# A change to a kernel

A Trainium2 kernel in raw Bass. Each change is traced through the code before it is run; then its result is given, and at the end why.

## The inputs

From the reference program:

~~~python
D_MODEL = 1024
BATCH = 1
SEQ = 1024
DEPTH = 1
D_MIX = D_MODEL
S5_WIDTH = D_MIX // 2
S5_GROUP = 16
S5_GROUPS = S5_WIDTH // S5_GROUP
S5_STATE = 64
S5_MAX_RE = -1e-4
DN_HEADS = 4
DN_HEAD_DIM = 128
DN_WIDTH = DN_HEADS * DN_HEAD_DIM
DN_CONV = 5
DN_CHUNK = 64
IN_COLS = S5_WIDTH + 4 * DN_WIDTH + 4 * DN_HEADS
N_EXPERT_GROUPS = 4
EXPERTS_PER_GROUP = 8
N_EXPERTS = N_EXPERT_GROUPS * EXPERTS_PER_GROUP
TOP_K = 2
D_EXPERT = 512
MOE_BLOCK = 128
NORM_EPS = 1e-6
kernel_name = 'hybrid_s5_gdn_hier_moe_encoder'
~~~

The reference program's inputs, by name, type and shape:

~~~text
x: float32 [1, 1024, 1024]
norm_mix: float32 [1, 1024]
w_in: float32 [1, 1024, 2576]
s5_lam_re: float32 [1, 2, 32, 64]
s5_lam_im: float32 [1, 2, 32, 64]
s5_log_dt: float32 [1, 2, 32]
s5_b_re: float32 [1, 2, 32, 64, 16]
s5_b_im: float32 [1, 2, 32, 64, 16]
s5_c_re: float32 [1, 2, 32, 16, 64]
s5_c_im: float32 [1, 2, 32, 16, 64]
s5_d: float32 [1, 512]
s5_w_glu: float32 [1, 512, 512]
s5_b_glu: float32 [1, 512]
gdn_conv_w: float32 [1, 5, 1536]
gdn_a_log: float32 [1, 2, 4]
gdn_dt_bias: float32 [1, 2, 4]
gdn_norm_w: float32 [1, 128]
w_out: float32 [1, 1024, 1024]
norm_ffn: float32 [1, 1024]
router_w_group: float32 [1, 1024, 4]
router_b_group: float32 [1, 4]
router_w_expert: float32 [1, 4, 1024, 8]
router_b_expert: float32 [1, 4, 8]
expert_w_gate: float32 [1, 32, 1024, 512]
expert_w_up: float32 [1, 32, 1024, 512]
expert_w_down: float32 [1, 32, 512, 1024]
norm_final: float32 [1024]
~~~

## The kernel

This version passes the check below. Parts that the changes do not touch are left out, as marked.

~~~python
from contextlib import ExitStack, contextmanager
import math
import concourse.bass as bass
from concourse import mybir
F32 = mybir.dt.float32
F32R = mybir.dt.float32r
I32 = mybir.dt.int32
U32 = mybir.dt.uint32
ALU = mybir.AluOpType
ACT = mybir.ActivationFunctionType
AX = mybir.AxisListType
P = 128
D = 1024
L = 1024
KT = D // P
TT = L // P
H = 4
# ... lines 18 to 36 left out
class Steps:
    def __init__(self, eng, sem):
        self.eng, self.sem, self.n = eng, sem, 0
    def __call__(self, ins):
        self.n += 1
        ins.then_inc(self.sem, 1)
# ... lines 43 to 49 left out
    def sb(self, name, shape, dt=F32, side="left"):
        return self.stack.enter_context(self.nc.sbuf_tensor(name, shape, dt, side=side))
# ... lines 52 to 98 left out
def in_projection(nc, core, c, a, out, tb, y_dram, filled, s5_dram, g_dram, z_dram):
    kv, qT, kT, rho = (out[n] for n in ("kv", "qT", "kT", "rho"))
# ... lines 101 to 112 left out
    split = core.sb("w_split", [P, 2, 2, KT * P], F32R)
    xs = out["x_rows"]
    rows = [q_rows, kv[:, 0:TT], kv[:, TT:2 * TT]]
    early = out["w_pieces"][:]
    split_flat = split[:].rearrange("p s w n -> p (s w n)")
# ... lines 118 to 128 left out
    bank = [tr_ps[:, n // 2, n % 2, :] for n in range(4)]
    names = ("made par_ld cw_ld x_sq x_ms x_rt x_h x_tr h_hi h_lo w_hi w_lo step z_eaten projected projected_out "
             "cw_turned cw_out convolved silu turned rows_out squared summed qk_ss qk_rt scaled back back_out").split()
    S = {n: core.sem("pj_" + n) for n in names}
# ... lines 133 to 148 left out
    t5 = s5_tables(core, c, a, s5, q_flat, kv[:].rearrange("p a n -> p (a n)"), signed[:],
                   [raw[:, 512 * n:512 * n + 512] for n in range(4)], sq[:], tr_ps, s5_dram)
    def piece(n):
# ... lines 152 to 158 left out
        return split[:, (n - CONV + 1) % 2]
# ... lines 160 to 173 left out
    with nc.Block() as block:
# ... lines 175 to 311 left out
        def _(act):
            def hi_rows(half):
                for n in range(KT * half, KT * half + KT):
                    k = n % KT
                    act.wait_ge(S["x_tr"], n + 1)
                    act.activation(hT[0][:, k, half * 512:half * 512 + 512], bank[n % 4], ACT.Copy,
                                   scale=normw[:, k:k + 1]).then_inc(S["h_hi"], 1)
            def hi_weights(n):
# ... lines 320 to 335 left out
                act.activation(piece(n)[:, 0], raw_piece(n), ACT.Copy).then_inc(S["w_hi"], 1)
            def z_out(t):
# ... lines 338 to 342 left out
                act.activation(out["ab"][:, t, :], mm_ps[:, t % 2, 1, DW - ZH:ZH], ACT.Copy
# ... lines 344 to 346 left out
            def u_out(t):
                act.wait_ge(S["projected"], TT + t + 1)
                act.activation(uS[:, :, t * GC:(t + 1) * GC],
                               mm_ps[:, t % 2, 0, :].rearrange("p (g q) -> p g q", q=GC), ACT.Copy
# ... lines 351 to 368 left out
            act.activation(cw[:].rearrange("p a n -> p (a n)"), bank[3][:, 0:60], ACT.Copy).then_inc(S["cw_out"], 1)
# ... lines 370 to 404 left out
            def rows_out(j):
# ... lines 406 to 412 left out
                act.activation(rows[j // 4][:, :, (j % 4) * P:(j % 4 + 1) * P],
                               tr_ps[:, 0].rearrange("p a (t n) -> p (a t) n", n=P), ACT.Copy
                               ).then_inc(S["rows_out"], 1)
            def back_out(i):
# ... lines 417 to 419 left out
                act.activation((qT, kT)[i // 4][:, i % 4, :], tr_ps[:, 1].rearrange("p a n -> p (a n)"), ACT.Copy
# ... lines 421 to 423 left out
            for j in range(NJ):
# ... lines 425 to 431 left out
                act.activation(convin[:, j % 2, 2:2 + L], mm_ps[:, j % 2].rearrange("p a n -> p (a n)"),
                               ACT.Copy).then_inc(S["projected_out"], 1)
# ... lines 434 to 458 left out
        def _(dve):
# ... lines 460 to 515 left out
            for j in range(NJ):
# ... lines 517 to 521 left out
                for tap in range(1, 5):
                    step.done()
                    ins = dve.scalar_tensor_tensor(out=acc[:, j % 2, :], in0=src[:, tap:tap + L],
                                                   scalar=cw[:, tap, j:j + 1], in1=acc[:, j % 2, :],
                                                   op0=ALU.mult, op1=ALU.add)
                    if tap < 4:
                        step(ins)
                ins.then_inc(S["convolved"], 1)
# ... lines 530 to 560 left out
def persistent(low, core):
    return {
# ... lines 563 to 567 left out
        "kv": core.sb("kv_rows", [P, 2 * TT, DW]),
# ... lines 569 to 578 left out
        self.c, self.a, self.tb, self.bank, self.g_dram = c, a, tb, bank, g_dram
# ... lines 580 to 599 left out
        step(dve.tensor_scalar(t1[:], t1[:], 0.0, None, ALU.max))
        step.done()
        step(dve.tensor_tensor(t1[:], t1[:], self.t2[:], ALU.add))
        step.done()
        step(dve.scalar_tensor_tensor(out=self.tb["g"][:], in0=t1[:], scalar=-1.0,
                                      in1=par[:, 1:2, :].broadcast_to([P, TT, 8]),
                                      op0=ALU.mult, op1=ALU.mult))
    def totals(self, dve):
        tb, step, bank = self.tb, self.step, self.bank
        dve.wait_ge(self.m, 1)
        step(dve.tensor_copy(tb["G"][:, :, 0:4], bank[:, 0:32].rearrange("p (t h) -> p t h", h=4)))
        step(dve.tensor_copy(tb["G"][:, :, 4:8], bank[:, 32:64].rearrange("p (t h) -> p t h", h=4)))
        step(dve.tensor_copy(self.t2[:], bank[:, 64:128].rearrange("p (t h) -> p t h", h=8)))
        step(dve.tensor_copy(self.gT[:], bank[0:8 * TT, P:3 * P].rearrange("p (d n) -> p d n", d=2)))
        step.done()
        step(dve.tensor_tensor(self.t3[:], self.t2[:], tb["G"][:], ALU.subtract))
        dve.wait_ge(self.s, 6)
        step(dve.tensor_scalar(tb["nbeta"][:], tb["beta"][:], -1.0, None, ALU.mult))
        step.done()
        step(dve.tensor_tensor(tb["nbetaG"][:], tb["nbeta"][:], tb["eG"][:], ALU.mult))
    def spill(self, sp):
        sp.wait_ge(self.v, 8)
        for d in range(2):
            sp.dma_start(self.g_dram[d].rearrange("t h n -> (t h) n"), self.gT[:, d]).then_inc(self.rows_out, 16)
        sp.wait_ge(self.rows_out, 32)
    def softplus(self, act):
        t1, t2, par, s = self.t1, self.t2, self.par, self.s
        act.wait_ge(self.v, 1)
        act.activation(t2[:], t1[:], ACT.Abs).then_inc(s, 1)
        act.wait_ge(s, 1)
        act.activation(t2[:], t2[:], ACT.Exp, scale=-1.0).then_inc(s, 1)
        act.wait_ge(s, 2)
        act.activation(t2[:], t2[:], ACT.Ln, bias=1.0).then_inc(s, 1)
        act.activation(par[:, 1, :], par[:, 1, :], ACT.Exp).then_inc(s, 1)
        act.activation(self.tb["beta"][:], self.xb, ACT.Sigmoid).then_inc(s, 1)
    def factors(self, act):
        tb, s = self.tb, self.s
        act.wait_ge(self.v, 9)
        act.activation(tb["eG"][:], tb["G"][:], ACT.Exp).then_inc(s, 1)
        act.activation(tb["eTot"][:], self.t2[:], ACT.Exp)
        act.activation(tb["kdec"][:], self.t3[:], ACT.Exp).then_inc(s, 1)
    def sums(self, pe):
        g = self.tb["g"]
        pe.wait_ge(self.v, 4)
        for d in range(2):
            pe.matmul(self.bank[:, 32 * d:32 * d + 32], self.c["upto"][d][:], g[:, :, 4 * d:4 * d + 4],
                      start=True, stop=True)
        pe.matmul(self.bank[:, 64:128], self.c["ones"][:], g[:].rearrange("p t h -> p (t h)"),
                  start=True, stop=True)
        for d in range(2):
            mm = pe.matmul(self.bank[0:8 * TT, P + P * d:2 * P + P * d], g[:].rearrange("p t h -> p (t h)"),
                           self.c["upto"][d][:], start=True, stop=True)
        mm.then_inc(self.m, 1)
def gate_tables(core):
    return {n: core.sb("tab_" + n, [P, TT, 8]) for n in ("g", "G", "beta", "eG", "eTot", "kdec", "nbeta", "nbetaG")}
def delta_schedule():
    steps = [("decay", 0), ("kk", 0), ("decay", 1), ("alev4", 0), ("alev5", 0), ("mask", 0), ("kk", 1), ("kq", 0),
             ("base", 0), ("spread_tt", 0), ("spread_t", 0)]
    for t in range(TT + 1):
        steps += [("z4", t), ("alev4", t + 1), ("read_k", t - 1), ("vb", t), ("d4", t), ("base", t + 1),
                  ("turn4", t), ("read_q", t - 1), ("z5", t), ("solve", t - 1), ("decay", t + 2), ("d5", t),
                  ("attend", t - 1), ("mask", t + 1), ("alev5", t + 1), ("turn5", t), ("add_o", t - 1),
                  ("new_state", t - 1), ("z6", t), ("kk", t + 2), ("kq", t + 1), ("d6", t),
                  ("spread_tt", t + 1), ("spread_t", t + 1)]
    for name, at in steps:
        if 0 <= at < TT and (name, at) != ("new_state", TT - 1):
            for d in range(1 if name == "base" else 2):
                yield name, at, d
def delta_net(nc, core, c, a, out, tb, o_sum, a_dram, x_dram, g_dram):
    qT, kT, kv = out["qT"], out["kT"], out["kv"]
    def buf(name, n=1):
        return [core.sb(f"{name}{d}", [P, n, H, P]) for d in range(2)]
    e_b, ab_b, as_b, at_b, tt_b = buf("decay", 2), buf("amat", 2), buf("alev", 2), buf("attn", 2), buf("TT", 2)
    t16_b, tt16_b, t_b, z_b = buf("T16"), buf("TT16"), buf("T"), buf("zc")
    vb_b, r_b, vn_b, vd_b, tmp_b, s_b = buf("vb"), buf("resid"), buf("vnew"), buf("vdec"), buf("otmp"), buf("state")
    tc_b = [core.sb(f"T16_cols{d}", [P, 2, H, 16]) for d in range(2)]
    NB = 2 * H * 8
    blk = core.sb("blocks", [NB, 272])
    blk_b = core.sb("blocks_b", [NB, 256])
    inv = core.sb("blocks_inv", [NB, 272])
# ... lines 680 to 691 stand in the diff
    def chunk(t, d):
        return t if d == 0 else TT - 1 - t
    def cols(t, d):
        ch = chunk(t, d)
        return slice(ch * P, ch * P + P)
    def per_head(table, t, d):
        return table[:, chunk(t, d), 4 * d:4 * d + 4].rearrange("p (h o) -> p h o", o=1).broadcast_to([P, H, P])
    def head_col(name, t, d, h):
        return tb[name][:, chunk(t, d), 4 * d + h:4 * d + h + 1]
    def rows(which, t, d):
        return kv[:, which * TT + chunk(t, d), :].rearrange("p (h n) -> p h n", h=H)
    def over_heads(m):
        return m.rearrange("p (o n) -> p o n", o=1).broadcast_to([P, H, P])
    HALF = (slice(0, 64), slice(64, 128))
    def early(d):
        return HALF[d]
    def late(d):
        return HALF[1 - d]
    def blocks8(x):
        return x[:].rearrange("p (u n) -> p u n", u=2)[:, :, 0:128].rearrange("p u (c j) -> p u c j", j=16)
    def block16(x):
        return x[:, 0:256].rearrange("p (c j) -> p c j", j=16)
    with nc.Block() as block:
        @block.sync
        def _(sp):
            def load_decay(t, d):
                if t >= 2:
                    sp.wait_ge(S["masked"][d], t - 1)
                    sp.wait_ge(S["amat"][d], t - 1)
                src = g_dram[d, chunk(t, d), 4 * d:4 * d + 4].rearrange("h n -> (h n)").partition_broadcast(P)
                sp.dma_start(e_b[d][:, t % 2].rearrange("p h n -> p (h n)"), src).then_inc(gb_ld[d][t % 2], 16)
            def store_amat(t):
                for d in range(2):
                    sp.wait_ge(S["amat"][d], t + 1)
                    sp.dma_start(a_dram[t, d][0:P * H * P].rearrange("(p n) -> p n", p=P),
                                 ab_b[d][:, t % 2].rearrange("p h n -> p (h n)")).then_inc(S["a_out"][d], 16)
            def load_blocks(t):
                for d in range(2):
                    sp.wait_ge(S["a_out"][d], 16 * (t + 1))
                    diag = a_dram[t, d].rearrange("(b n) -> b n", b=8)[:, 0:16 * H * P].rearrange(
                        "b (r m) -> b r m", m=H * P)
                    to = (blk, blk_b)[d]
                    for h in range(H):
                        at = 32 * d + 8 * h
                        sp.dma_start(to[at:at + 8, 0:256].rearrange("b (r j) -> b r j", j=16),
                                     diag[:, :, h * P:h * P + 16]).then_inc(S["blk_ld"][d], 16)
            def inverses(t):
                sp.wait_ge(based, t + 1)
                for d in range(2):
                    lanes = slice(32 * d, 32 * d + 32)
                    sp.dma_start(x_dram[t, 1 - d, d], inv[lanes, 0:256]).then_inc(x_out, 16)
                    sp.dma_start(x_dram[t, d, d], inv_t[lanes, :]).then_inc(x_out, 16)
                sp.wait_ge(x_out, 64 * (t + 1))
                for d in range(2):
                    if t:
                        sp.wait_ge(S["t16"][d], t)
                        sp.wait_ge(S["tt16"][d], t)
                    for w in (1, 0):
                        sp.dma_start(tc_b[d][:, w], x_dram[t, w, d].rearrange(
                            "(h b) (r c) -> (b r) h c", h=H, c=16)).then_inc(S["tc_ld"][d], 16)
            for t in range(2):
                for d in range(2):
                    load_decay(t, d)
            store_amat(0)
            load_blocks(0)
            store_amat(1)
            inverses(0)
            load_blocks(1)
            for t in range(TT):
                if t + 2 < TT:
                    for d in range(2):
                        load_decay(t + 2, d)
                if t + 1 < TT:
                    inverses(t + 1)
                if t + 2 < TT:
                    store_amat(t + 2)
                    load_blocks(t + 2)
        @block.tensor
        def _(pe):
            def wait(name, d, n):
                if n > 0:
                    pe.wait_ge(S[name][d], n)
            def heads(dst, lhs, rhs):
                for h in range(H):
                    mm = pe.matmul(dst[:, h, :], lhs(h), rhs(h), start=True, stop=True)
# ... lines 777 to 788 stand in the diff
                    wait("zc", d, 3 * t)
                    wait("alev", d, 2 * t + 1)
                    wait("tt16", d, t + 1)
                    heads(X[d], lambda h: as_b[d][:, 0, h, :], lambda h: tt16_b[d][:, 0, h, :]).then_inc(S["z"][d], 1)
                elif name == "d4":
                    wait("zc", d, 3 * t + 1)
                    wait("tt6", d, t)
                    wait("t16", d, t + 1)
                    heads(Y[d], lambda h: t16_b[d][:, 0, h, :], lambda h: z_b[d][:, 0, h, :]).then_inc(S["dd"][d], 1)
                elif name in ("turn4", "turn5"):
                    wait("tt", d, 2 * t + (1 if name == "turn4" else 2))
                    for h in range(H):
                        mm = pe.transpose(X[d][:, h, :], tt_b[d][:, b, h, :], c["ident"][:])
                    mm.then_inc(S["t"][d], 1)
                elif name == "z5":
                    wait("alev", d, 2 * t + 2)
                    wait("t_out", d, 2 * t + 1)
                    heads(X[d], lambda h: as_b[d][:, 1, h, :], lambda h: tt_b[d][:, b, h, :]).then_inc(S["z"][d], 1)
                elif name == "d5":
                    wait("zc", d, 3 * t + 2)
                    heads(Y[d], lambda h: t_b[d][:, 0, h, :], lambda h: z_b[d][:, 0, h, :]).then_inc(S["dd"][d], 1)
                elif name == "z6":
                    wait("t_out", d, 2 * t + 2)
                    wait("amat", d, t + 1)
                    lo, up = late(d), early(d)
                    for h in range(H):
                        mm = pe.matmul(X[d][up, h, 0:64], ab_b[d][lo, b, h, up], tt_b[d][lo, b, h, lo],
                                       start=True, stop=True)
                    mm.then_inc(S["z"][d], 1)
                elif name == "d6":
                    wait("zc", d, 3 * t + 3)
                    up = early(d)
                    for h in range(H):
                        mm = pe.matmul(Y[d][up, h, 0:64], t_b[d][up, 0, h, up], z_b[d][up, 0, h, 0:64],
                                       start=True, stop=True)
# ... lines 824 to 834 stand in the diff
                    wait("r", d, t + 1)
                    heads(V[d], lambda h: tt_b[d][:, b, h, :], lambda h: r_b[d][:, 0, h, :]).then_inc(S["solved"][d], 1)
                elif name == "attend":
                    wait("vdec", d, t + 1)
                    wait("vn", d, t + 1)
                    heads(V[d], lambda h: at_b[d][:, b, h, :], lambda h: vn_b[d][:, 0, h, :]).then_inc(S["av"][d], 1)
                elif name == "new_state":
                    wait("o_part", d, t + 1)
                    heads(O[d], lambda h: rows(0, t, d)[:, h, :], lambda h: vd_b[d][:, 0, h, :]
                          ).then_inc(S["kv"][d], 1)
        @block.vector
        def _(dve):
            def wait(name, d, n):
                if n > 0:
                    dve.wait_ge(S[name][d], n)
            step = Steps(dve, base_step)
            def invert_blocks(t):
                n8, x8, n16, x16 = blocks8(blk), blocks8(inv), block16(blk), block16(inv)
                for d in range(2):
                    wait("blk_ld", d, 64 * (t + 1))
                if t:
                    dve.wait_ge(x_out, 64 * t)
                step(dve.tensor_copy(block16(blk)[32:64], blk_b[32:64].rearrange("p (j r) -> p r j", r=16)))
                for r in range(1, 8):
                    part = prod[:, 0:2 * r * r].rearrange("p (u c j) -> p u c j", u=2, j=r)
                    step.done()
                    step(dve.tensor_tensor(part, x8[:, :, 0:r, 0:r],
                                           n8[:, :, r:r + 1, 0:r].broadcast_to([NB, 2, r, r]), ALU.mult))
                    step.done()
                    step(dve.tensor_reduce(x8[:, :, 0:r, r], part, AX.X, ALU.add))
                cube = prod[:].rearrange("p (c i j) -> p c i j", c=8, j=8)
                mid = half[:].rearrange("p (c i) -> p c i", i=8)
                step.done()
                step(dve.tensor_tensor(cube, x16[:, 0:8, 0:8].rearrange("p c (o j) -> p c o j", o=1
                                                                        ).broadcast_to([NB, 8, 8, 8]),
                                       n16[:, 8:16, 0:8].rearrange("p (o i) j -> p o i j", o=1
                                                                   ).broadcast_to([NB, 8, 8, 8]), ALU.mult))
                step.done()
                step(dve.tensor_reduce(mid, cube, AX.X, ALU.add))
                step.done()
                step(dve.tensor_tensor(cube, mid.rearrange("p c (o i) -> p c o i", o=1).broadcast_to([NB, 8, 8, 8]),
                                       x16[:, 8:16, 8:16].rearrange("p (o i) r -> p o r i", o=1
                                                                    ).broadcast_to([NB, 8, 8, 8]), ALU.mult))
                step.done()
                step(dve.tensor_reduce(x16[:, 0:8, 8:16], cube, AX.X, ALU.add))
                step.done()
                dve.tensor_copy(inv_t[:].rearrange("p (r c) -> p r c", c=16), x16.rearrange("p c r -> p r c")
                                ).then_inc(based, 1)
            step(dve.memset(inv[:], 0.0))
            step.done()
            step(dve.memset(inv[:].rearrange("p (a b) -> p a b", b=17)[:, :, 0:1], 1.0))
            for d in range(2):
                dve.memset(s_b[d][:], 0.0).then_inc(S["state"][d], 1)
# ... lines 888 to 909 stand in the diff
                    wait("solved", d, t - 1)
                    dve.tensor_tensor(tt_b[d][:, b], tt16_b[d][:, 0], Y[d][:], ALU.add).then_inc(S["tt"][d], 1)
                elif name == "d5":
                    wait("dd", d, 3 * t + 2)
                    wait("tt", d, 2 * t + 1)
                    dve.tensor_tensor(tt_b[d][:, b], tt_b[d][:, b], Y[d][:], ALU.add).then_inc(S["tt"][d], 1)
                elif name == "read_k":
                    wait("ks", d, t + 1)
                    wait("vb", d, t + 1)
                    wait("solved", d, t)
                    for h in range(H):
                        ins = dve.scalar_tensor_tensor(out=r_b[d][:, 0, h, :], in0=V[d][:, h, :],
                                                       scalar=head_col("nbetaG", t, d, h), in1=vb_b[d][:, 0, h, :],
                                                       op0=ALU.mult, op1=ALU.add)
                    ins.then_inc(S["r"][d], 1)
                elif name == "attend":
                    wait("av", d, t + 1)
                    wait("o_part", d, t + 1)
                    dst = o_sum[:, ch, :].rearrange("p (h n) -> p h n", h=H) if t < TT // 2 else tmp_b[d][:, 0]
                    dve.tensor_tensor(dst, tmp_b[d][:, 0], V[d][:], ALU.add).then_inc(S["o"][d], 1)
                elif name == "new_state":
                    wait("kv", d, t + 1)
                    wait("state", d, t + 1)
                    for h in range(H):
                        ins = dve.scalar_tensor_tensor(out=s_b[d][:, 0, h, :], in0=s_b[d][:, 0, h, :],
                                                       scalar=head_col("eTot", t, d, h), in1=O[d][:, h, :],
                                                       op0=ALU.mult, op1=ALU.add)
                    ins.then_inc(S["state"][d], 1)
        @block.scalar
        def _(act):
            def wait(name, d, n):
                if n > 0:
                    act.wait_ge(S[name][d], n)
            for name, t, d in delta_schedule():
                b, up = t % 2, early(d)
                if name == "decay":
                    act.wait_ge(gb_ld[d][b], 16 * (t // 2 + 1))
                    for h in range(H):
                        ins = act.activation(e_b[d][:, b, h, :], e_b[d][:, b, h, :], ACT.Abs, scale=-1.0,
                                             bias=head_col("G", t, d, h))
# ... lines 950 to 955 stand in the diff
                    wait("dd", d, n - 1)
                    act.activation(z_b[d][:, 0], X[d][:], ACT.Copy).then_inc(S["zc"][d], 1)
                elif name == "z6":
                    wait("z", d, 3 * t + 3)
                    wait("dd", d, 3 * t + 2)
                    act.activation(z_b[d][up, 0, :, 0:64], X[d][up, :, 0:64], ACT.Copy).then_inc(S["zc"][d], 1)
                elif name == "turn4":
                    wait("t", d, 2 * t + 1)
                    wait("dd", d, 3 * t)
                    act.activation(t_b[d][:, 0], X[d][:], ACT.Copy).then_inc(S["t_out"][d], 1)
                elif name == "turn5":
                    wait("t", d, 2 * t + 2)
                    wait("dd", d, 3 * t + 2)
                    act.activation(t_b[d][up, 0, :, up], X[d][up, :, up], ACT.Copy).then_inc(S["t_out"][d], 1)
                elif name == "d6":
                    wait("dd", d, 3 * t + 3)
                    act.activation(tt_b[d][up, b, :, late(d)], Y[d][up, :, 0:64], ACT.Copy).then_inc(S["tt6"][d], 1)
                elif name == "solve":
                    wait("solved", d, t + 1)
                    wait("av", d, t)
                    act.activation(vn_b[d][:, 0], V[d][:], ACT.Copy).then_inc(S["vn"][d], 1)
                    wait("kv", d, t)
                    for h in range(H):
                        ins = act.activation(vd_b[d][:, 0, h, :], V[d][:, h, :], ACT.Copy,
                                             scale=head_col("kdec", t, d, h))
                    ins.then_inc(S["vdec"][d], 1)
                elif name == "read_q":
                    wait("qs", d, t + 1)
                    wait("o", d, t)
                    wait("o_added", d, t - 4)
                    for h in range(H):
                        ins = act.activation(tmp_b[d][:, 0, h, :], O[d][:, h, :], ACT.Copy,
                                             scale=head_col("eG", t, d, h))
                    ins.then_inc(S["o_part"][d], 1)
        @block.gpsimd
        def _(pool):
            def wait(name, d, n):
                if n > 0:
                    pool.wait_ge(S[name][d], n)
            def level(t, lv, d):
                wait("amat", d, t + 1)
                wait("z", d, 3 * (t - 1) + 1 + lv)
                pool.tensor_tensor(as_b[d][:, lv], ab_b[d][:, t % 2], over_heads(c["level"][d][:, lv, :]),
                                   ALU.mult).then_inc(S["alev"][d], 1)
            def expand(dst, d, w):
                cells = tc_b[d][:, w].rearrange("p h (o c) -> p h o c", o=1).broadcast_to([P, H, 8, 16])
                mask = c["diag16"][:].rearrange("p (o b c) -> p o b c", o=1, c=16).broadcast_to([P, H, 8, 16])
                return pool.tensor_tensor(dst[d][:, 0].rearrange("p h (b c) -> p h b c", c=16), cells, mask, ALU.mult)
            for name, t, d in delta_schedule():
                ch = chunk(t, d)
                if name == "mask":
                    wait("decay", d, t + 1)
                    wait("av", d, t - 1)
                    pool.tensor_tensor(at_b[d][:, t % 2], e_b[d][:, t % 2], over_heads(c["upto"][d][:]), ALU.mult
                                       ).then_inc(S["masked"][d], 1)
                elif name in ("alev4", "alev5"):
                    level(t, 0 if name == "alev4" else 1, d)
                elif name == "vb":
                    wait("r", d, t)
                    pool.tensor_tensor(vb_b[d][:, 0], rows(1, t, d), per_head(tb["beta"], t, d), ALU.mult
                                       ).then_inc(S["vb"][d], 1)
                elif name == "spread_tt":
                    wait("tc_ld", d, 32 * (t + 1))
                    wait("tt", d, 2 * t - 1)
                    wait("z", d, 3 * t - 2)
                    expand(tt16_b, d, 1).then_inc(S["tt16"][d], 1)
                elif name == "spread_t":
                    wait("dd", d, 3 * t - 2)
                    expand(t16_b, d, 0).then_inc(S["t16"][d], 1)
                elif name == "add_o" and t >= TT // 2:
                    wait("o", d, t + 1)
                    wait("o", 1 - d, TT - t)
                    acc = o_sum[:, ch, :].rearrange("p (h n) -> p h n", h=H)
                    pool.tensor_tensor(acc, acc, tmp_b[d][:, 0], ALU.add).then_inc(S["o_added"][d], 1)
COOKED = (("B", 2 * 2 * NP5 * GC), ("C", 2 * 2 * NP5 * GC), ("pw", 2 * (T5 + 1) * 2 * NP5),
          ("npi", (T5 + 1) * 2 * NP5), ("tau", 2 * NP5))
COOKED_COLS = sum(n for _, n in COOKED)
def s5_cooked(flat):
    parts, at = {}, 0
    for name, n in COOKED:
# ... lines 1036 to 1042 left out
class s5_discretised:
# ... lines 1044 to 1090 left out
    def act_part(self, act, part):
        s, lam, DJ = self.s, self.lam, 2 * NP5
        if part == 0:
            act.wait_ge(self.m, 1)
            act.activation(lam.rearrange("p i n -> p (i n)"), self.banks[0][:, 0:3 * DJ], ACT.Copy
# ... lines 1096 to 1105 left out
        elif part == 3:
            C = s5_cooked(self.cooked)["C"]
            act.wait_ge(self.m, 2)
            for i in range(8):
                ri, d, half = i // 4, (i // 2) % 2, i % 2
                dj = NP5 * d + 8 * half
                act.activation(C[:, ri, dj:dj + 8, :], self.banks[1 + i // 4][:, (i % 4) * P:(i % 4 + 1) * P]
                               .rearrange("p (j q) -> p j q", q=GC), ACT.Copy).then_inc(self.ev, 1)
# ... lines 1114 to 1222 left out
class s5_tables:
    HJ = NP5 // 2
    def __init__(self, core, c, a, s5, q_rows, kv, signed, stages, tmp, tr_ps, dram):
        self.core, self.c, self.a, self.s5, self.dram = core, c, a, s5, dram
        self.k5 = s5_cooked(s5.cooked)
        self.q_rows, self.heads, self.k_rows, self.v_rows = q_rows, s5.space, kv[:, 0:4096], kv[:, 4096:8192]
# ... lines 1229 to 1242 left out
        names = ("v ld ramped cleared E_made turned turned_out angles twiddled G_made bd k_mm k_part kernel_out kernel skipped "
                 "m_st").split()
        self.S = {n: core.sem("s5t_" + n) for n in names}
# ... lines 1246 to 1281 left out
        S = self.S
# ... lines 1283 to 1313 left out
        S = self.S
# ... lines 1315 to 1330 left out
        S = self.S
# ... lines 1332 to 1342 left out
    def E_out(self, act, u):
        S = self.S
        for n in range(4 * u, 4 * u + 4):
# ... lines 1346 to 1349 left out
            act.activation(self.stage[slot], self.banks[n % 4], ACT.Copy).then_inc(S["turned_out"], 1)
    def u_out(self, act, m):
        S = self.S
        act.wait_ge(S["turned"], 17 + m)
        act.activation(self.q_rows[:, 512 * m:512 * m + 512], self.banks[m % 4], ACT.Copy).then_inc(S["turned_out"], 1)
# ... lines 1355 to 1373 left out
        S = self.S
# ... lines 1375 to 1381 left out
    def kernel(self, act, u):
        S = self.S
        KK = self.KK[u // 2]
        act.wait_ge(S["k_mm"], u + 1)
        if u % 2 == 0:
            act.activation(KK[:, :, 0:T5, :], self.kp, ACT.Copy).then_inc(S["kernel_out"], 1)
        else:
            act.activation(KK[:, :, T5:, :], self.kp[:, :, 1:T5, :], ACT.Copy).then_inc(S["k_part"], 1)
# ... lines 1390 to 1402 left out
        S = self.S
# ... lines 1404 to 1407 left out
    def after(self, dve, dst, x, y, op, mark=None):
        self.step.done()
        ins = dve.tensor_tensor(dst, x, y, op)
        if mark is None:
            self.step(ins)
        else:
            ins.then_inc(self.S[mark], 1)
# ... lines 1415 to 1431 left out
        S = self.S
# ... lines 1433 to 1446 left out
        S = self.S
# ... lines 1448 to 1457 left out
        S = self.S
# ... lines 1459 to 1480 left out
        step, S = self.step, self.S
# ... lines 1482 to 1487 left out
        S, KK = self.S, self.KK[hf]
# ... lines 1489 to 1501 left out
def s5_mixer(nc, core, c, a, s5_dram, ring, tab_ld, rho, yT, x1, wo, next_ld):
# ... lines 1503 to 1514 left out
    names = "ld vmm rot z scan state ymm yout turned gelu glu gate out".split()
    S = {n: core.sem("s5m_" + n) for n in names}
# ... lines 1517 to 1523 left out
    with nc.Block() as block:
# ... lines 1525 to 1536 left out
        def _(pe):
# ... lines 1538 to 1549 left out
            def outputs(j):
                if j % 4 == 0 and j >= 8:
                    pe.wait_ge(S["yout"], 2 * (j // 4 - 1))
                pe.wait_ge(S["state"], 4 * (j + 1))
# ... lines 1554 to 1591 left out
        def _(dve):
# ... lines 1593 to 1595 left out
            for j in range(NP5):
# ... lines 1597 to 1611 left out
                if j >= 2:
                    dve.wait_ge(S["state"], 4 * (j - 1))
# ... lines 1614 to 1622 left out
        def _(pool):
            n = NC5 - 1
            for j in range(NP5):
# ... lines 1626 to 1632 left out
                for s in range(2):
                    for d in range(2):
# ... lines 1635 to 1639 left out
                        pool.tensor_tensor(dst, zs[:, b, d, :, 0:n], factor, ALU.mult).then_inc(S["state"], 1)
        @block.scalar
        def _(act):
            yv = ys[:].rearrange("p t (j h q) -> p h j t q", j=NP5, h=2)
            for n in range(NP5 // 4):
                act.wait_ge(S["ymm"], 4 * (n + 1))
                for h in range(2):
                    act.activation(yv[:, h, 4 * n:4 * n + 4], yps[:, n % 2, h].rearrange("p j (t q) -> p j t q", t=T5),
                                   ACT.Copy).then_inc(S["yout"], 1)
# ... lines 1649 to 1662 left out
def gated_norm(nc, core, c, a, o_sum, zs, ydn, s5_dram, z_dram, ring, tab_ld):
# ... lines 1664 to 1669 left out
    ld, sqd, red, rtd, rsd, nrm, turned, out, gated = (core.sem("gn_" + n) for n in
                                                       "ld sq red rt rs nrm turned out gated".split())
# ... lines 1672 to 1674 left out
    with nc.Block() as block:
# ... lines 1676 to 1685 left out
        def _(act):
# ... lines 1687 to 1693 left out
            for t in range(TT):
                act.wait_ge(turned, t + 1)
                act.activation(ydn[:, :, t * P:(t + 1) * P], ps[:, t % 2, :].rearrange("p (h n) -> p h n", h=H),
                               ACT.Copy, scale=nw[:, 0:1]).then_inc(out, 1)
# ... lines 1698 to 1726 left out
def out_projection(nc, core, c, a, ys5, ydn, x1, wo, sq, next_ld, logits, h_dram, filled):
# ... lines 1728 to 1744 left out
    names = "w_hi y_hi w_lo y_lo par mm x1 sq ms rt rs h turned hT lg store0 store1".split()
    S = {n: core.sem("op_" + n) for n in names}
# ... lines 1747 to 1753 left out
    with nc.Block() as block:
# ... lines 1755 to 1853 left out
        def _(act):
            def turned(t):
                for half in range(2):
# ... lines 1857 to 1860 left out
                    act.activation(hT[:, t % 2, 4 * half:4 * half + 4, :],
                                   tr_ps[:, half, :].rearrange("p (k n) -> p k n", k=4), ACT.Copy
                                   ).then_inc(S["hT"], 1)
            def split_w(half, k):
                act.activation(piece(wo_hi, k, half), piece(wo, k, half), ACT.Copy).then_inc(S["w_hi"], 1)
            def split_y(t, half):
                if t >= 2:
                    act.wait_ge(S["mm"], t - 1)
                act.activation(y_part(y_hi, t, half), y_piece(t, half), ACT.Copy).then_inc(S["y_hi"], 1)
# ... lines 1870 to 1901 left out
def router(nc, core, c, a, logits, rt, wg, wu, early):
# ... lines 1903 to 1911 left out
    both = core.sb("r_both", [P, TT, NEXP])
# ... lines 1913 to 1925 left out
    pg, v, s, m, hit = (core.sem("r_" + n) for n in "pool dve act pe hit".split())
# ... lines 1927 to 1932 left out
    with nc.Block() as block:
# ... lines 1934 to 1963 left out
        def _(dve):
            step = Steps(dve, v)
            TTo = dve.tensor_tensor
            def seq(ins_of, mark=None):
                step.done()
                ins = ins_of()
                if mark is None:
                    step(ins)
                else:
                    ins.then_inc(mark, 1)
# ... lines 1974 to 2048 left out
def experts(nc, core, c, a, rt, h_dram, y_dram, wg, wu, early):
# ... lines 2050 to 2067 left out
    names = ("piece_hi piece_lo piece_mm gate_mm up_mm x_turned xT_hi xT_lo silu hid h_turned hT_hi hT_lo down_mm "
             "y_out idx turn").split()
    S = {n: core.sem("ex_" + n) for n in names}
# ... lines 2071 to 2094 left out
    with nc.Block() as block:
# ... lines 2096 to 2214 left out
        def _(act):
# ... lines 2216 to 2219 left out
            def rows_out(b):
                act.wait_ge(S["x_turned"], b + 1)
                act.activation(xT_hi[:].rearrange("p k n -> p (k n)"), x_ps[:].rearrange("p a n -> p (a n)"),
                               ACT.Copy).then_inc(S["xT_hi"], 1)
            def split(s, j, loaded, mm_count):
                act.wait_ge(ld[j], loaded)
                if mm_count is not None:
                    act.wait_ge(S["piece_mm"], mm_count)
                act.activation(hi[:, slot(s, j), :], flat(j), ACT.Copy).then_inc(S["piece_hi"], 1)
# ... lines 2229 to 2232 left out
            for j in range(4):
                split(0, j, 16, None)
# ... lines 2235 to 2237 left out
            split(1, 0, 32, 3)
            split(1, 1, 32, 4)
            rows_out(1)
            split(1, 2, 32, 5)
            split(1, 3, 32, 6)
            with pairs(act, count) as i:
                for b, s in odd_and_even(i):
# ... lines 2245 to 2247 left out
                    with act.If(b < count + 1):
                        for j in (4, 5):
                            split(s, j, b * 16, b * 6 + (j - 3))
# ... lines 2251 to 2253 left out
                    with act.If(b < count + 1):
                        act.wait_ge(S["h_turned"], b)
                        act.activation(hT_hi[:].rearrange("p k n -> p (k n)"), h_ps[:], ACT.Copy
                                       ).then_inc(S["hT_hi"], 1)
                    with act.If(b + 1 < count):
                        split(1 - s, 0, b * 16 + 32, b * 6 + 3)
                        split(1 - s, 1, b * 16 + 32, b * 6 + 4)
                    with act.If(b < count):
                        rows_out(b + 1)
                    with act.If(b + 1 < count):
                        split(1 - s, 2, b * 16 + 32, b * 6 + 5)
                        split(1 - s, 3, b * 16 + 32, b * 6 + 6)
                    with act.If(b < count + 1):
                        act.wait_ge(S["piece_mm"], b * 6 + 6)
                        act.wait_ge(stored[1 - s], i * 16 + 16)
                        act.activation(y[:, 1 - s, :], y_ps[:].rearrange("p a n -> p (a n)"), ACT.Copy
# ... lines 2270 to 2275 left out
            act.activation(sg[:, 0:1], c["ones"][:, 0:1], ACT.Copy)
# ... lines 2277 to 2325 left out
def combine(nc, core, c, a, x1, rt, y_dram, out):
# ... lines 2327 to 2334 left out
    add, sqd, msd, rtd, rsd, res_s = (core.sem("cb_" + n) for n in "add sq ms rt rs res".split())
# ... lines 2336 to 2398 left out
        core = Core(nc, whole)
# ... lines 2400 to 2464 left out
~~~

## The check

Each version is built for the chip and then run in the instruction-level simulator with its race detector on. The run must end, and the outputs must be finite and agree with the reference within bounds. A version can fail by a data race, a semaphore race, a deadlock, NaN or inf, wrong values, a read of memory that it has not written, or a refusal by the build. The simulator fills memory that was never written with NaN and refuses most reads of bytes that still belong to an earlier tile. The race detector takes semaphore waits and drains, with what follows from them, as order. Queue order serves between TensorE's matmuls and transposes, except in the row-tile case below; on another engine it does not order a compute instruction's write after an earlier compute instruction's read, whatever the distance. It also counts as data races, when nothing orders them, two engines on one PSUM bank and 32-partition quadrant, reads included; two matmuls from different row tiles of one tiling mode into one bank and quadrant; and two Pool instructions in which different Q7 cores both read or both write the same 16 partitions, the cores being counted from each operand's start partition. A wait on an engine's compute instruction covers its earlier compute instructions. Most reads of SBUF or PSUM bytes last written under another tensor's name are refused, padding included.

## Change 1, to the kernel above

~~~diff
--- before.py
+++ after.py
@@ -680,12 +680,15 @@
     inv_t = core.sb("blocks_inv_t", [NB, 256])
     prod = core.sb("blocks_prod", [NB, 512])
     half = core.sb("blocks_half", [NB, 64])
+    k_keys = core.sb("keys_by_keys", [P, TT, H, P])
+    k_queries = core.sb("keys_by_queries", [P, TT, H, P])
+    SHARED = TT // 2
     X = [core.ps(f"bank_x{d}", [P, H, P]) for d in range(2)]
     Y = [core.ps(f"bank_y{d}", [P, H, P]) for d in range(2)]
     V = [core.ps(f"bank_v{d}", [P, H, P]) for d in range(2)]
     O = [core.ps(f"bank_o{d}", [P, H, P]) for d in range(2)]
     names = ("kk kq absd decay masked amat attn alev t16 tt16 z zc dd tt t tt6 ks r solved vn vdec vb qs o_part "
-             "av kv o o_added state a_out blk_ld tc_ld t_out").split()
+             "av kv o o_added state a_out blk_ld tc_ld t_out kept_kk kept_kq").split()
     S = {n: [core.sem(f"dn_{n}{d}") for d in range(2)] for n in names}
     gb_ld = [[core.sem(f"dn_gb_ld{d}{s}") for s in range(2)] for d in range(2)]
     based, base_step, x_out = core.sem("dn_based"), core.sem("dn_base_step"), core.sem("dn_x_out")
@@ -777,12 +780,14 @@
                 return mm
             for name, t, d in delta_schedule():
                 cs, b = cols(t, d), t % 2
-                if name == "kk":
+                if name == "kk" and t < SHARED:
                     wait("state", d, t - 1)
                     wait("amat", d, t)
+                    wait("kept_kk", d, t)
                     heads(O[d], lambda h: kT[:, h, cs], lambda h: kT[:, h, cs]).then_inc(S["kk"][d], 1)
-                elif name == "kq":
+                elif name == "kq" and t < SHARED:
                     wait("attn", d, t)
+                    wait("kept_kq", d, t)
                     wait("o", d, t - 1)
                     heads(V[d], lambda h: kT[:, h, cs], lambda h: qT[:, h, cs]).then_inc(S["kq"][d], 1)
                 elif name == "z4":
@@ -824,11 +829,13 @@
                     mm.then_inc(S["dd"][d], 1)
                 elif name == "read_k":
                     wait("state", d, t + 1)
-                    wait("attn", d, min(t + 2, TT))
+                    wait("attn", d, min(t + 2, SHARED))
+                    wait("kept_kq", d, min(t + 2, SHARED))
                     wait("o", d, t)
                     heads(V[d], lambda h: kT[:, h, cs], lambda h: s_b[d][:, 0, h, :]).then_inc(S["ks"][d], 1)
                 elif name == "read_q":
-                    wait("amat", d, min(t + 3, TT))
+                    wait("amat", d, min(t + 3, SHARED))
+                    wait("kept_kk", d, min(t + 3, SHARED))
                     heads(O[d], lambda h: qT[:, h, cs], lambda h: s_b[d][:, 0, h, :]).then_inc(S["qs"][d], 1)
                 elif name == "solve":
                     wait("tt6", d, t + 1)
@@ -888,22 +895,30 @@
             for name, t, d in delta_schedule():
                 ch, b = chunk(t, d), t % 2
                 if name == "kk":
-                    wait("kk", d, t + 1)
+                    if t < SHARED:
+                        wait("kk", d, t + 1)
+                    else:
+                        wait("kept_kk", 1 - d, TT - t)
+                    gram = O[d] if t < SHARED else k_keys[:, ch]
                     wait("decay", d, t + 1)
                     wait("z", d, 3 * (t - 1))
                     wait("alev", d, 2 * (t - 1))
                     wait("a_out", d, 16 * (t - 1))
                     for h in range(H):
-                        ins = dve.scalar_tensor_tensor(out=ab_b[d][:, b, h, :], in0=O[d][:, h, :],
+                        ins = dve.scalar_tensor_tensor(out=ab_b[d][:, b, h, :], in0=gram[:, h, :],
                                                        scalar=head_col("nbeta", t, d, h), in1=e_b[d][:, b, h, :],
                                                        op0=ALU.mult, op1=ALU.mult)
                     ins.then_inc(S["amat"][d], 1)
                 elif name == "base":
                     invert_blocks(t)
                 elif name == "kq":
-                    wait("kq", d, t + 1)
+                    if t < SHARED:
+                        wait("kq", d, t + 1)
+                    else:
+                        wait("kept_kq", 1 - d, TT - t)
+                    gram = V[d][:] if t < SHARED else k_queries[:, ch]
                     wait("masked", d, t + 1)
-                    dve.tensor_tensor(at_b[d][:, b], V[d][:], at_b[d][:, b], ALU.mult).then_inc(S["attn"][d], 1)
+                    dve.tensor_tensor(at_b[d][:, b], gram, at_b[d][:, b], ALU.mult).then_inc(S["attn"][d], 1)
                 elif name == "d4":
                     wait("dd", d, 3 * t + 1)
                     wait("tt16", d, t + 1)
@@ -950,6 +965,12 @@
                     ins.then_inc(S["absd"][d], 1)
                     wait("absd", d, t + 1)
                     act.activation(e_b[d][:, b], e_b[d][:, b], ACT.Exp, scale=-1.0).then_inc(S["decay"][d], 1)
+                elif name == "kk" and t < SHARED:
+                    wait("amat", d, t + 1)
+                    act.activation(k_keys[:, chunk(t, d)], O[d][:], ACT.Copy).then_inc(S["kept_kk"][d], 1)
+                elif name == "kq" and t < SHARED:
+                    wait("attn", d, t + 1)
+                    act.activation(k_queries[:, chunk(t, d)], V[d][:], ACT.Copy).then_inc(S["kept_kq"][d], 1)
                 elif name in ("z4", "z5"):
                     n = 3 * t + (1 if name == "z4" else 2)
                     wait("z", d, n)
~~~

### Trace

1. The diff by hunk.
 - Allocation: `k_keys` and `k_queries`, each `[P, TT, H, P]` fp32, `SHARED = 4`, and two semaphore names (four semaphores).
 - PE `kk`/`kq`: issued only for t < 4, with waits on `kept_kk` and `kept_kq`.
 - PE `read_k`/`read_q`: waits on `attn`/`amat` capped at 4, plus kept waits; banks V and O.
 - DVE `kk`/`kq`: for t >= 4 they read the SBUF copies, waiting on the other direction's kept semaphore.
 - ACT: new copies O to `k_keys` and V to `k_queries`.

2. Are the shared products the same matrices? `chunk(t,0)=t` and `chunk(t,1)=7-t`. Direction 0 computes chunks 0 to 3 and direction 1 computes 7 to 4. Both directions form `kT[cs].T @ kT[cs]` and `kT[cs].T @ qT[cs]`, with nothing of d except the chunk. Decay, beta and mask are applied afterwards. The values are equal.

3. Is the wait count right? At t=4, d=0, chunk 4 comes from d=1 at t=3, whose increment makes 4, and `TT - t` is 4. At t=7, chunk 7 comes from d=1 at t=0, count 1, and `TT - t` is 1. At t=5, d=1, chunk 2 comes from d=0 at t=2, count 3, and the wait is 3. Each chunk slot is written once, before its only kind of reader.

4. Bank O.
 - `kk(0)` writes, DVE reads and raises `amat` to 1, and ACT waits `amat` 1 before copying. The two readers do not meet.
 - `kk(1)` waits `amat` 1 and `kept_kk` 1. In loop T, `kk(T+2)` waits `state` T+1, which `new_state(T-1)` supplies on top of the initial 1.
 - `read_q(0)` runs in loop 1 after `kk(2)`, and waits `amat` 3 and `kept_kk` 3. `read_q(1)` follows `kk(3)` and waits 4 and 4. `read_q(6)` waits 4 and 4, and its prior O reader, DVE `new_state(5)`, is covered by `wait("state", d, t + 1)` in `read_k(6)`. `new_state` on PE still waits `o_part`.

5. Bank V.
 - `kq(1)` in loop 0 waits `attn` 1 and `kept_kq` 1. `kq(3)` in loop 2 waits 3, 3 and `o` 2, which `attend(1)` supplies.
 - `read_k(0)` waits 2 and 2; `read_k(2)` waits 4 and 4, after `kq(3)`. `read_k(7)` still waits `o` 7.
 - `solve` waits `r`, and `attend` waits `vn` and `vdec`. ACT's copy waits `attn`, so DVE and ACT never share the bank.

6. The capped `attn` wait did a second job: PE `attend(t)` reads `at_b[d][b]`, which DVE writes in `kq(t)`. For t=4 the needed count is 5, and PE no longer waits for it. Does anything else order this? PE `solve(4)` waits `r` 5. The DVE instruction raising `r` in `read_k(4)` stands in loop 5, behind `kq(4)` of loop 3. The check says that a wait on an engine's compute instruction covers its earlier compute instructions, so the write is ordered. The same holds at t=7, through `r` 8.

7. The capped `amat` wait: `z6(t)` keeps `wait("amat", d, t + 1)`, and the Pool `level` has its own. Nothing on PE reads `ab_b` without it.

8. DVE lost its `kk`/`kq` waits for t >= 4. Overwriting `ab_b[b]` needs the t-2 readers done: `z` 3(t-1) covers `z6(t-2)`, `alev` 2(t-1) covers Pool, and `a_out` 16(t-1) covers the store. `e_b` comes from `decay` t+1. For `at_b`, `masked` t+1 stands after Pool's `av` t-1, which is PE's `attend(t-2)`. Later overwrites of `e_b` by `load_decay` still wait `masked` and `amat`.

9. Other banks that leaned on these waits.
 - X: `z4` waits `zc`, `d4` waits `zc` before `turn4`, `z5` and `z6` wait `t_out`, and `d5` waits `zc` before `turn5`.
 - Y: `d4` waits `tt6`; `turn4` and `turn5` wait `tt` 2t+1 and 2t+2 before `d5` and `d6`. None of them used the capped counts.

10. Can the ACT queue deadlock? ACT at `kk(t)` waits for DVE's `kk(t)`, which needs PE at the same entry, `decay(t)`, `alev(t-2)`, `z6(t-2)` and the store of t-2, all earlier in `delta_schedule`. At the start, ACT passes `decay(0)`, `kk(0)` needs only DVE and PE, and then `decay(1)` follows. ACT `kq(0)` needs `masked` 1, which Pool gives after `alev4/5(0)` on `amat` 1. On SP, `load_decay(t+2)` needs `masked` and `amat` t+1, both before `decay(t+2)`. DVE `kk(4)` in loop 2 needs `kept_kk` 4 from ACT `kk(3)` in loop 1. Every wait points backwards, so there is no cycle.

11. Operand legality. ACT reads PSUM and writes fp32 SBUF, `[P,H,P]` on both sides. DVE `scalar_tensor_tensor` takes two SBUF inputs starting at partition 0, and the `tensor_tensor` likewise. `gram[:, h, :]` works for the bank handle and for the sliced view. Every copied byte was written by matmul under the same bank name. Each new semaphore has one incrementing engine.

12. Space. The new buffers add 2 x 16384 = 32768 bytes. Printed buffers:
 - five double pairs 40960, four pairs 16384, six pairs 24576, `tc_b` 1024, block buffers 1088+1024+1088+1024+2048+256 = 6528, sum 89472;
 - `kv` 32768, `qT` and `kT` 32768, `o_sum` 16384 and tables 2048 bring 173440;
 - with the new ones 206208.
 The Trainium skill's SBUF page gives about 208 KiB usable, 212992 bytes. That leaves about 6,700. Constants `ident`, `ones`, `upto`, `level`, `diag16` take about 4608, leaving roughly 2176 for `rho`, `ab`, norms and the like. Whether `x_rows` and `w_pieces` share bytes with other buffers is in lines left out, so the full sum cannot be formed.

13. Weighing. No order, value or deadlock fault was found. The riskiest new access is PE's `attend(t)` on `at_b` for t >= 4, closed by `wait("r", d, t + 1)` in `solve`. The remaining doubt is a build refusal for SBUF space, which the printed buffers neither show nor exclude. The forecast is a pass, with that refusal as the main alternative.

Verdict before the run: it passes the check (chance of passing: 73 in 100).

### Result

The version passed the check. It also gave the right result on a Trainium2 chip.

## Why change 1 passed

A near version failed with a data race:

~~~text
PsumBankConflict: PSUM bank conflict (core 0): Activation READ(bank_o0) and the earlier DVE READ(bank_o0) both use PSUM bank 6, partitions 0-31, and nothing orders them: the earlier instruction is DVE instruction #298 and engine Activation is only synchronized with DVE instructions through #290.
[cut]
~~~

From that version to this one:

~~~diff
--- before.py
+++ after.py
@@ -967,8 +967,8 @@
                     act.activation(e_b[d][:, b], e_b[d][:, b], ACT.Exp, scale=-1.0).then_inc(S["decay"][d], 1)
                 elif name == "kk" and t < SHARED:
-                    wait("kk", d, t + 1)
+                    wait("amat", d, t + 1)
                     act.activation(k_keys[:, chunk(t, d)], O[d][:], ACT.Copy).then_inc(S["kept_kk"][d], 1)
                 elif name == "kq" and t < SHARED:
-                    wait("kq", d, t + 1)
+                    wait("attn", d, t + 1)
                     act.activation(k_queries[:, chunk(t, d)], V[d][:], ACT.Copy).then_inc(S["kept_kq"][d], 1)
                 elif name in ("z4", "z5"):
~~~

The riskiest point is the second reader that the change adds to each Gram bank. DVE reads `O[d]` and `V[d]` to form `ab_b` and `at_b`, and ScalarE now copies the same banks into `k_keys` and `k_queries`. By the check's rule, two engines on one PSUM bank and 32-partition quadrant need an order even when both only read. The Trainium skill's PSUM page states the same and reports errors on trn2 for read against read.

In this version `wait("amat", d, t + 1)` and `wait("attn", d, t + 1)` hold ScalarE until the DVE instruction that raised the count has finished; that covers the four per-head reads. The near version waited `kk` and `kq`, which PE raises, so both readers were released together. Its message says so for `bank_o0`, bank 6: DVE instruction #298 was the earlier read, while Activation was synchronized only through #290. The same race on `V[d]` is likely; the message does not name it.

PE is then kept off the banks by `kept_kk` and `kept_kq` in the next `kk`/`kq` and in `read_q`/`read_k`. The later SBUF reads wait `TT - t` on the other direction, the exact count of the copy that wrote that chunk. The capped `attn` wait leaves `at_b` ordered for `attend` through `wait("r", d, t + 1)` in `solve`.

The trace in hindsight. The forecast was right. Steps 4 and 5 decided it: ScalarE copies a bank only after `amat` or `attn`, which is exactly what the near version lacked, and PE returns only after the kept counts. Step 6 closed the less visible risk, `at_b` for t >= 4, through `r`. Step 12 rested in part on left-out lines: the printed buffers recount to 206208 bytes, about 6,700 below about 208 KiB, and the build's acceptance settles the doubt about the rest. The run on the chip gave the right result as well.

To carry over. When a change adds a second engine as reader of a PSUM bank, check that it waits on the first reader's completion and not only on the matmul, and that the next matmul into the bank waits for both. When a wait count is capped, look for another buffer that the old count also ordered.
